# A change to a kernel

A Trainium2 kernel in raw Bass. Each change is traced through the code before it is run; then its result is given, and at the end why.

## The inputs

From the reference program:

~~~python
D_MODEL = 1024
BATCH = 1
SEQ = 512
DEPTH = 1
DEC_BATCH = 8
DEC_SEQ = 4
PAST_LEN = 2048
PAGE_SIZE = 128
HEAD_DIM = 64
N_SB_HEADS = 4
DIL_GROUPS = ((128, 1), (512, 4), (2048, 16))
N_DIL_GROUPS = 3
HEADS_PER_DIL_GROUP = 2
N_DIL_HEADS = N_DIL_GROUPS * HEADS_PER_DIL_GROUP
N_FOX_HEADS = 6
N_HEADS = N_SB_HEADS + N_DIL_HEADS + N_FOX_HEADS
N_KV_HEADS = N_SB_HEADS + N_FOX_HEADS
MIX_WIDTH = N_HEADS * HEAD_DIM
N_BRANCHES = 3
N_IN = 3 * MIX_WIDTH + N_FOX_HEADS + N_BRANCHES * D_MODEL
ATTN_SCALE = HEAD_DIM ** -0.5
ALIBI_MAX_EXP = 8.0
Q_BLOCK = 128
N_GROUPS = 4
EXPERTS_PER_GROUP = 4
N_EXPERTS = N_GROUPS * EXPERTS_PER_GROUP
TOP_K_FINE = 2
D_EXPERT = 256
N_MOD = 6
EPS = 1e-6
kernel_name = 'hybrid_sb_dilated_fox_hmoe_step'
~~~

The reference program's inputs, by name, type and shape:

~~~text
x_prompt: float32 [1, 512, 1024]
x_sample: float32 [8, 4, 1024]
cache_kv: float32 [160, 1, 128, 2, 10, 64]
cache_fox_logf: float32 [160, 1, 128, 6]
cache_dil1: float32 [8, 1, 128, 2, 2, 64]
cache_dil2: float32 [8, 1, 512, 2, 2, 64]
cache_dil3: float32 [8, 1, 2048, 2, 2, 64]
page_table: int32 [8, 16]
c_prompt: float32 [1, 1024]
c_sample: float32 [8, 1024]
norm1: float32 [1, 1024]
norm2: float32 [1, 1024]
w_mod: float32 [1, 1024, 6144]
b_mod: float32 [1, 6144]
w_in: float32 [1, 1024, 6150]
b_f: float32 [1, 6]
w_br_sb: float32 [1, 256, 1024]
w_br_dil: float32 [1, 128, 1024]
w_br_fox: float32 [1, 384, 1024]
w_o: float32 [1, 1024, 1024]
w_rg: float32 [1, 1024, 4]
b_rg: float32 [1, 4]
w_re: float32 [1, 1024, 16]
b_re: float32 [1, 16]
w1: float32 [1, 16, 1024, 256]
w3: float32 [1, 16, 1024, 256]
w2: float32 [1, 16, 256, 1024]
norm_f: float32 [1024]
~~~

## The kernel

This version passes the check below. Parts that the changes do not touch are left out, as marked.

~~~python
import numpy as np
import concourse.bass as bass
from concourse import mybir
from contextlib import ExitStack
F32 = mybir.dt.float32
I32 = mybir.dt.int32
ALU = mybir.AluOpType
ACT = mybir.ActivationFunctionType
AX = mybir.AxisListType.X
P = 128
D = 1024
KD = D // P
# ... lines 13 to 15 left out
TOK = SEQ + NB * NT
# ... lines 17 to 28 left out
DILATION = (1, 4, 16)
DIL_COLS = (256, 512, 512)
TOP = 2
CROWS = 64
OVER = 16
CHUNKS = NEXP + OVER
WSLOTS = 4
RING = 3
PAD_ROW = 4 * TOP * TOK
def const_table():
    parts, at = {}, 0
    r = np.arange(P)[:, None].astype(np.float64)
    c = np.arange(P)[None, :].astype(np.float64)
    tabs = {
        "ident": (r == c) * 1.0,
        "ones": np.ones((P, P)),
        "later_key": (r > c) * 1.0,
        "later_page": ((r > c) & (r // PAGES == c // PAGES)) * 1.0,
        "causal_add": np.where(c > r, NEG, 0.0),
        "strict_mul": (r < c) * 1.0,
    }
    for hh in range(2):
        for g in range(3):
            n = DIL_COLS[g]
            dist = r - (np.arange(n)[None, :] - (n - P))
            ok = (dist >= 0) & (dist % DILATION[g] == 0)
            if g == 0:
                ok &= dist <= 128
            tabs[f"dil{g}{hh}"] = np.where(ok, -SLOPES[g][hh] * dist, NEG)
    sd = np.zeros((P, 3, NT, 2))
    for g in range(3):
        for t in range(NT):
            for hh in range(2):
                dist = (128 + t - r[:, 0]) if g == 0 else DILATION[g] * (128 - r[:, 0])
                sd[:, g, t, hh] = np.where(dist <= 128 * DILATION[g], -SLOPES[g][hh] * dist, NEG)
    tabs["dil_past"] = sd.reshape(P, 24)
    nb = np.zeros((P, 64))
    sm = np.zeros((P, 16))
    for s in range(NT):
        for t in range(NT):
            for h in range(4):
                sm[s, 4 * h + t] = float(s < t)
            for h in range(NFOX):
                nb[s, 16 + 4 * h + t] = 0.0 if s <= t else NEG
            for g in range(3):
                for hh in range(2):
                    ok = (s <= t) if g == 0 else (s == t)
                    nb[s, 40 + 8 * g + 2 * t + hh] = -SLOPES[g][hh] * (t - s) if ok else NEG
    tabs["new_add"] = nb
    tabs["new_strict"] = sm
    sel = np.zeros((P, NFOX, P))
    for h in range(NFOX):
        sel[h, h] = 1.0
    tabs["pick_head"] = sel.reshape(P, NFOX * P)
    ids = np.zeros((P, 6 + P))
    ids[:, 0:5] = r + 128 * np.arange(5)
    ids[:, 5] = np.arange(P) // CROWS
    ids[:, 6:] = np.arange(P)
    tabs["moe_ids"] = ids
    tabs["fold"] = (np.arange(P)[:, None] % 32 == np.arange(32)[None, :]) * 1.0
    tabs["count4"] = np.tile(np.arange(4.0), (P, 5))
    for n, t in tabs.items():
        parts[n] = (at, at + t.shape[1])
        at += t.shape[1]
    return parts, np.concatenate([t for t in tabs.values()], axis=1).astype(np.float32)
SMALL = ("ident", "ones", "later_key", "later_page", "causal_add", "strict_mul", "dil_past", "new_add",
         "new_strict", "fold", "count4")
SERIES = {
    "forget_rows": ("lf_rowT", "lf_rowt", "lf_rows"),
    "past_steps": ("lf_tot", "lf_late", "lf_after", "lf_tr", "lf_past"),
    "own_keys": ("new_mm", "new_abs", "new_ln", "spn_ready", "new_a", "new_t", "new_exp", "new_ready",
                 "o_zero"),
# ... lines 101 to 107 stand in the diff
class Chain:
    def __init__(self, eng, sem):
        self.eng, self.sem, self.n, self.turn = eng, sem, 0, 0
    def __call__(self, ins):
        ins.then_inc(self.sem, 1)
        self.n += 1
        self.eng.wait_ge(self.sem, self.turn + self.n)
    def enter(self, i, per):
        self.turn, self.at, self.per = i * per, self.n, per
    def leave(self, turns):
        assert self.n - self.at == self.per, (self.n - self.at, self.per)
        self.turn, self.n = 0, self.at + turns * self.per
ARENA = 24128
def trunk_kernel(nc, I, O):
    parts, _ = const_table()
    ctx = ExitStack()
    with ctx:
        def sb(name, shape, dt=F32):
            return ctx.enter_context(nc.sbuf_tensor(name, shape, dt))
        sems = {}
        def sem(name):
            if name not in sems:
                sems[name] = ctx.enter_context(nc.semaphore(name))
            return sems[name]
        def done_at(name):
            for series, names in SERIES.items():
                if name in names:
                    return sem(series), names.index(name) + 1
        xT = sb("xT", [P, KD, TOK])
        hT = sb("hT", [P, KD, TOK])
        oT = sb("oT", [P, 6, TOK])
        modT = sb("modT", [P, 48, 9])
        vecT = sb("vecT", [P, 72])
        gainA = sb("gainA", [P, KD, 9])
        rstd = sb("rstd", [P, TOK])
        small = sb("small", [P, sum(parts[n][1] - parts[n][0] for n in SMALL)])
        wring = sb("wring", [P, 3, 4096])
        wr_sb = sb("wr_sb", [P, KD, 20])
        br_sb = sb("br_sb", [P, 20])
        qbd = sb("qbd", [P, NB, 64])
        wnew = sb("wnew", [NT, NB, 64])
        mnew = sb("mnew", [NT, NB, 32])
        spnew = sb("spnew", [NT, NB, 16])
        fox_past = sb("fox_past", [P, P, NFOX])
        ptab = sb("ptab", [1, P], I32)
        pidx = sb("pidx", [P, 1], I32)
        wf_sb = sb("wf_sb", [P, KD, NFOX])
        bf_sb = sb("bf_sb", [NFOX, 1])
        eps_sb = sb("eps_sb", [P, 1])
        ncn = sb("ncn", [NB * NT, NFOX])
        lfnew = sb("lfnew", [NT, NB, NFOX])
        arena = sb("arena", [P, ARENA])
        vs_d = nc.dram_tensor("v_sample_rows", [NB * NT, 1024], F32, kind="Internal").ap()
        h_d = nc.dram_tensor("expert_in_rows", [TOK, D], F32, kind="Internal").ap()
        y_d = nc.dram_tensor("expert_out_rows", [TOP * TOK, D], F32, kind="Internal").ap()
        gate_d = nc.dram_tensor("gate_tiles", [P, 24, TOK], F32, kind="Internal").ap()
        mod_d = nc.dram_tensor("mod_rows_late", [9, 4 * D], F32, kind="Internal").ap()
        nc_d = nc.dram_tensor("ncum_sample_rows", [NB * NT, NFOX], F32, kind="Internal").ap()
        cs = {}
        off = 0
        for n in SMALL:
            w = parts[n][1] - parts[n][0]
            cs[n] = small[:, off:off + w]
            off += w
        ident, ones, later_key, later_page = (cs[n] for n in ("ident", "ones", "later_key", "later_page"))
        def place(at, *shape):
            n = int(np.prod(shape))
            assert at + n <= ARENA, (at, shape)
            a = arena[:, at:at + n]
            if len(shape) == 2:
                a = a.rearrange("p (a b) -> p a b", b=shape[1])
            if len(shape) == 3:
# ... lines 180 to 254 left out
        gate_in = hT
# ... lines 256 to 262 left out
        flat_h = hT[:, :, :].rearrange("p a b -> p (a b)")
# ... lines 264 to 370 left out
        MODS = 4
# ... lines 372 to 386 left out
        def _(sp):
# ... lines 388 to 409 left out
            for c in range(MODS):
# ... lines 411 to 415 left out
            for t, (kind, c) in enumerate(MIXED):
                if t < 3:
                    sp.wait_ge(sem("w_used"), MODS - 2 + t)
# ... lines 419 to 421 left out
                chunk(MODS + t, (MODS + t) % 3, (wi if kind == "z" else wm)[:, 512 * c:512 * c + 512])
# ... lines 423 to 451 left out
            def shift_copy(g, b):
# ... lines 453 to 456 left out
                sp.dma_start(dst.rearrange("(s n) -> s n", s=16),
                             src.rearrange("(s n) -> s n", s=16)).then_inc(sem("shift"), 16)
# ... lines 459 to 606 left out
            sp.wait_ge(sem("shift"), 16 * 24)
# ... lines 608 to 644 left out
        def _(pool):
# ... lines 646 to 707 left out
            def settle():
                link(nc.gpsimd.tensor_tensor(carried[0:1, :], ones[0:1, 0:1], ones[0:1, 0:1], ALU.mult))
# ... lines 710 to 727 left out
                if c >= WSLOTS:
                    pool.wait_ge(sem("h_mm"), c - WSLOTS + 1)
                    pool.wait_ge(sem("y_mm"), c - WSLOTS + 1)
                    settle()
                for n, name in enumerate(("w1", "w3")):
                    pool.indirect_dma_start(
                        out=w13_at[slot][:, n, :], out_offset=None,
                        in_=I[name][0].rearrange("e (p k) f -> (e p) (k f)", p=P),
                        in_offset=bass.IndirectOffsetOnAxis(ap=w13_i[:, j:j + 1], axis=0),
                        bounds_check=NEXP * P - 1, oob_is_err=False).then_inc(sem(f"ld_e{slot}"), 16)
                for n in range(2):
                    pool.indirect_dma_start(
                        out=w2_at[slot][:, n, :], out_offset=None, in_=I["w2"][0].rearrange("e f d -> (e f) d"),
                        in_offset=bass.IndirectOffsetOnAxis(ap=w2_i[:, n, j:j + 1], axis=0),
                        bounds_check=NEXP * DE - 1, oob_is_err=False).then_inc(sem(f"ld_e{slot}"), 16)
            settle()
            gather(0)
            over_weights(1)
            for m in range(1, RING):
                gather(m)
            over_weights(3)
            for c in range(CHUNKS):
                scatter(c)
                if c % 2 == 0 and c // 2 + RING < CHUNKS // 2:
                    gather(c // 2 + RING)
                if c % 2 and c + WSLOTS < CHUNKS:
                    over_weights(c + WSLOTS)
        @block.tensor
        def _(pe):
            def mm(out, lhsT, rhs, start=True, stop=True, **k):
                return T.matmul(out, lhsT, rhs, start=start, stop=stop, **k)
            def mm_tokens(bank, lhsT, rhs, start, stop, rows=P):
                for s in range(2):
                    last = mm(psum[0:rows, bank + s, 0:HALF], lhsT, rhs[:, HALF * s:HALF * s + HALF], start, stop)
                return last
            pe.wait_ge(sem("ld_const"), 16 * 6)
            pe.wait_ge(sem("ld_c"), 16 * 6)
            pe.wait_ge(*done_at("c_silu"))
            for k in range(KD):
                T.transpose(banks[7][:, 9 * k:9 * k + 9], c_tmp[0:9, 128 * k:128 * k + 128], ident[0:9, 0:9])
            T.transpose(banks[7][:, 128:200], rows72[0:72, :], ident[0:72, 0:72]).then_inc(sem("c_steps"), 1)
            pe.wait_ge(sem("ld_x"), 32)
            for k in range(KD):
                if k >= 4:
                    pe.wait_ge(sem("x_evD" if k % 2 else "x_evA"), (k - 4) // 2 + 1)
                for i in range(4):
                    last = T.transpose(banks[k % 4][:, 128 * i:128 * i + 128], xin[:, i, 128 * k:128 * k + 128], ident)
                last.then_inc(sem("x_t"), 1)
            for k in range(KD):
                last = T.transpose(banks[4][:, 32 * k:32 * k + 32], xin[0:32, 4, 128 * k:128 * k + 128],
                                   ident[0:32, 0:32])
            last.then_inc(sem("x_t"), 1)
            def mod_chunk(u, bank):
                for r in range(2):
                    for q in range(4):
                        k = 2 * q + r
                        last = mm(banks[bank][32 * q:32 * q + 32, :], cT[:, k, :],
                                  wring[:, u, 512 * k:512 * k + 512], r == 0, r == 1, skip_group_check=True)
                last.then_inc(sem("w_used"), 1)
            def mod_fold(u, bank):
                mm(banks[bank][0:9, :], cs["fold"][:, 0:9], mod_rows[:, u, :]).then_inc(sem("mod_t"), 1)
            def mod_turn(u, bank):
                for j in range(4):
                    last = T.transpose(banks[bank][:, 128 * j:128 * j + 128], mod_rows[:, u, 128 * j:128 * j + 128], ident)
                last.then_inc(sem("mod_t"), 1)
            pe.wait_ge(*done_at("cT_ready"))
            pe.wait_ge(sem("x_evA"), 4)
            pe.wait_ge(sem("x_evD"), 4)
            for c in range(MODS):
                if c >= 3:
                    pe.wait_ge(sem("mod_ev"), c - 2)
                pe.wait_ge(sem(f"ld_w{c % 3}"), 16 * (c // 3 + 1))
                mod_chunk(c % 3, c % 3)
# ... lines 801 to 814 stand in the diff
            def fold_late():
                for c in folds:
                    pe.wait_ge(sem("mod_rows"), c + 1)
                    mod_fold(c % 3, 4 + c % 3)
                folds.clear()
            for t, (kind, c) in enumerate(MIXED):
                slot = (MODS + t) % 3
                pe.wait_ge(sem(f"ld_w{slot}"), 16 * ((MODS + t) // 3 + 1))
                if kind == "m":
                    pe.wait_ge(sem("mod_ev"), c - 2)
                    mod_chunk(slot, 4 + c % 3)
                    folds.append(c)
                    continue
                for j in range(4):
                    n = 4 * c + j
                    if n >= 2:
                        pe.wait_ge(sem("z_ev"), n - 1)
                    for k in range(KD):
                        w = wring[:, slot, 512 * k + 128 * j:512 * k + 128 * j + 128]
                        last = mm_tokens(2 * (n % 2), w, hT[:, k, :], k == 0, k == KD - 1)
                    last.then_inc(sem("z_mm"), 1)
                    if j == 0:
                        fold_late()
            fold_late()
            pe.wait_ge(sem("ld_f"), 32)
            pe.wait_ge(sem("mod_ev"), 12)
            for k in range(KD):
                last = mm_tokens(4, wf_sb[:, k, :], hT[:, k, :], k == 0, k == KD - 1, NFOX)
            last.then_inc(sem("f_steps"), 1)
            pe.wait_ge(*done_at("lf_tot"))
            mm(banks[7][:, 0:NFOX], later_page, lf_tot[:, 0, :]).then_inc(sem("past_steps"), 1)
            def gate_unit(u):
                t, half = u // 2, u % 2
                c = t // 2
                if u % 4 == 0:
                    slot, turn = gate_slot(c), (c - 1) // 3
                    pe.wait_ge(sem(f"ld_w{slot if c else 2}"), 16 * (7 + (turn + (slot == 2) if c else 0)))
                if u >= 4:
                    pe.wait_ge(sem("gate_ev"), u - 1)
                for k in range(KD):
                    last = mm(banks[gate_bank(u)][:, 0:HALF], gate_w[gate_slot(c)][:, k, 128 * (t % 2):128 * (t % 2) + 128],
                              hT[:, k, HALF * half:HALF * half + HALF], k == 0, k == KD - 1)
                last.then_inc(sem("gate_mm"), 1)
            pe.wait_ge(sem("z_ev"), 24)
            for u in FIRST:
                gate_unit(u)
            pe.wait_ge(*done_at("lf_after"))
            pe.wait_ge(sem("mod_ev"), 12)
            for h in range(NFOX):
                dst = banks[0][:, 128 * h:128 * h + 128] if h < 4 else banks[1][:, 128 * (h - 4):128 * (h - 3)]
                last = T.transpose(dst, lf_scan[:, h, :], ident)
            last.then_inc(sem("past_steps"), 1)
            pe.wait_ge(*done_at("lf_rowT"))
            for i in range(4):
                T.transpose(banks[6][:, 6 * i:6 * i + 6], logfT[0:6, 128 * i:128 * i + 128], ident[0:6, 0:6])
            T.transpose(banks[6][0:32, 24:30], logfT[0:6, SEQ:TOK], ident[0:6, 0:6])
            T.transpose(banks[6][0:32, 32:38], ncumT[0:6, SEQ:TOK], ident[0:6, 0:6]).then_inc(sem("forget_rows"), 1)
            pe.wait_ge(*done_at("lf_past"))
            for i in range(5):
                n = P if i < 4 else 32
                for g in range(4):
                    if i:
                        pe.wait_ge(sem("kt_ev" if g < 2 else "vt_ev"), 2 * (i - 1) + g % 2 + 1)
                    elif g >= 2:
                        pe.wait_ge(sem("gate_ev"), g - 1)
                    for j in range(4):
                        last = T.transpose(banks[g][0:n, 128 * j:128 * j + 128],
                                           zT[:, 8 + 4 * g + j, 128 * i:128 * i + n], ident)
                    last.then_inc(sem("kv_t"), 1)
            pe.wait_ge(sem("kt_ev"), 10)
            pe.wait_ge(sem("vt_ev"), 10)
            pe.wait_ge(*done_at("lf_rows"))
# ... lines 887 to 894 left out
            for h in range(4):
# ... lines 896 to 902 left out
                for n, kt in enumerate((3, 2, 1, 0)):
# ... lines 904 to 907 left out
                    for k2 in range(kt + 1, 4):
                        last = mm(bk[:, 128 * k2:SEQ], ones, sb_sp[h % 2][:, k2, 128 * k2:SEQ], False, k2 == 3)
# ... lines 910 to 1051 left out
            def column_max_back(i, b0):
                pe.wait_ge(sem("dg_ready"), i * 2 + (b0 + 1))
                mm(banks[6][:, 128:160], ones[0:32, :], s_dg[0:32, b0 % 2, :]).then_inc(sem("m_b"), 1)
            def sticks(i, b0):
# ... lines 1056 to 1059 left out
                mm(a, ones, s_y[:, 16:272], False, False)
                mm(a.rearrange("p (a b) -> p a b", b=16), ones[0:NT, :],
                   s_sn[0:NT, b0 % 2, :].unsqueeze(1).to_broadcast([NT, PAGES, 16]), False, True).then_inc(sem("a_mm"), 1)
            def sums(i, b0):
                pe.wait_ge(sem("r_ready"), i * 2 + (b0 + 1))
                mm(banks[6][:, 160:192], ones, s_r[:, b0 % 2, :], True, False)
                mm(banks[6][:, 160:192], ones[0:NT, :], s_rn[0:NT, b0 % 2, :], False, True).then_inc(sem("l_mm"), 1)
# ... lines 1067 to 1140 left out
            for n in range(GATES):
# ... lines 1142 to 1145 left out
                for k in kts:
                    last = mm_tokens(2 * (n % 4), wbr[:, k, 128 * m:128 * m + 128], oT[:, k, :], k == kts[0], k == kts[-1])
# ... lines 1148 to 1217 left out
            rb = r_b.rearrange("p i e -> p (i e)")
            mm(banks[1][:, 0:80], cs["strict_mul"], rb)
            last = mm(banks[1][:, 80:160], ones, rb)
            last.then_inc(sem("routing"), 1)
            pe.wait_ge(*done_at("onehot_ready"))
            for n in range(10):
                r = rows_of(n // TOP)
                last = mm(banks[7][:, 0:3 * CHUNKS], slot_oh[0:r, n, :], pay_c[0:r, n, :], n == 0, n == 9)
            last.then_inc(sem("routing"), 1)
            def turn_rows(c):
                m = c // 2
                pe.wait_ge(sem(f"ld_g{m % RING}"), 16 * (m // RING + 1))
                if c >= 2:
                    pe.wait_ge(sem("xg_ev"), c - 1)
                r = slice(CROWS * (c % 2), CROWS * (c % 2) + CROWS)
                for k in range(KD):
                    last = T.transpose(banks[c % 2][:, CROWS * k:CROWS * k + CROWS],
                                       xrow[r, m % RING, 128 * k:128 * k + 128], ident[r, r])
                last.then_inc(sem("xg_t"), 1)
            def hidden(c):
                slot = c % WSLOTS
                pe.wait_ge(sem("xg_ev"), c + 1)
                pe.wait_ge(sem(f"ld_e{slot}"), (64 if c % 2 else 48) * (c // WSLOTS + 1))
                if c >= 2:
                    pe.wait_ge(sem("hid_ready"), c - 1)
                for k in range(KD):
                    for side in range(2):
                        f0 = DE * k + P * side
                        last = mm(banks[2 + c % 2][CROWS * side:CROWS * side + CROWS, 0:256],
                                  xg[:, c % RING, CROWS * k:CROWS * k + CROWS], w13_at[slot][:, :, f0:f0 + P],
                                  k == 0, k == KD - 1, skip_group_check=True)
                last.then_inc(sem("h_mm"), 1)
            def turn_hidden(c):
                pe.wait_ge(sem("hid_ready"), c + 1)
                if c:
                    pe.wait_ge(sem("hidT_ev"), c)
                T.transpose(banks[4][:, 0:P], hidr[:, c % RING, :], ident).then_inc(sem("hid_t"), 1)
            def outputs(c):
                pe.wait_ge(sem("hidT_ev"), c + 1)
                if c >= 2:
                    pe.wait_ge(sem("yc_ev"), c - 1)
                for k in range(2):
                    for side in range(2):
                        last = mm(banks[5 + c % 2][CROWS * side:CROWS * side + CROWS, :],
                                  hidT[:, c % RING, CROWS * k:CROWS * k + CROWS],
                                  w2_at[c % WSLOTS][:, k, 512 * side:512 * side + 512],
                                  k == 0, k == 1, skip_group_check=True)
                last.then_inc(sem("y_mm"), 1)
            turn_rows(0)
            turn_rows(1)
            for c in range(CHUNKS):
                hidden(c)
                if c:
                    outputs(c - 1)
                if c + 2 < CHUNKS:
                    turn_rows(c + 2)
                turn_hidden(c)
            outputs(CHUNKS - 1)
        @block.scalar
        def _(act):
            link = Chain(act, sem("act_own"))
            def f(out, in_, fn, **k):
                return A.activation(out, in_, fn, **k)
            A.preload_act_table_set("natural_log_exp_and_others")
            act.wait_ge(sem("ld_c"), 16 * 6)
            f(c_tmp[0:9, :], c_raw[0:9, :], ACT.Exp, scale=-1.0).then_inc(sem("c_steps"), 1)
            for k in range(0, KD, 2):
                act.wait_ge(sem("x_t"), k + 1)
                A.copy(xT[:, k, 0:SEQ], banks[k % 4]).then_inc(sem("x_evA"), 1)
            def squares(updated=None):
                for k in range(KD):
                    if updated:
# ... lines 1290 to 1295 stand in the diff
                             bias=modT[:, shift + k, 0:1])
                last.then_inc(sem("h_ready"), 1)
            def norm_root(n):
                act.wait_ge(sem("ss"), n + 1)
                link(f(as_halves(rstd[:, :]), halves(5), ACT.Ln, scale=1.0 / D, bias=eps_sb[:, 0:1]))
                f(rstd[:, :], rstd[:, :], ACT.Exp, scale=-0.5).then_inc(sem("rs"), 1)
            act.wait_ge(sem("x_evD"), 4)
            act.wait_ge(sem("x_evD"), 5)
# ... lines 1304 to 1314 stand in the diff
                    act.wait_ge(sem("w_used"), c + 1)
                    act.wait_ge(sem("mod_t"), c - 2)
                    A.copy(mod_rows[:, c % 3, :], banks[4 + c % 3]).then_inc(sem("mod_rows"), 1)
                    continue
                for n in range(4 * c, 4 * c + 4):
                    act.wait_ge(sem("z_mm"), n + 1)
                    A.copy(as_halves(zT[:, n, :]), halves(2 * (n % 2))).then_inc(sem("z_ev"), 1)
            act.wait_ge(*done_at("f_abs"))
            link(f(fscr[0:NFOX, 2, :], fscr[0:NFOX, 1, :], ACT.Exp))
            f(fscr[0:NFOX, 3, :], fscr[0:NFOX, 2, :], ACT.Ln, bias=1.0).then_inc(sem("f_steps"), 1)
            def gate_out(u):
                t, half = u // 2, u % 2
                n = t // STAGE
                act.wait_ge(sem("gate_mm"), u + 1)
                if n >= 2 and u % (2 * STAGE) == 0:
                    act.wait_ge(sem(f"st_g{n % 2}"), 16 * (n // 2))
                A.copy(gate_st[:, t % (2 * STAGE), HALF * half:HALF * half + HALF], banks[gate_bank(u)][:, 0:HALF]
                       ).then_inc(sem("gate_ev"), 1)
            for u in FIRST:
                gate_out(u)
            for i in range(5):
                n = P if i < 4 else 32
                for g in range(2):
                    act.wait_ge(sem("kv_t"), 4 * i + g + 1)
                    A.copy(ktok[i][0:n, 512 * g:512 * g + 512], banks[g][0:n, :]).then_inc(sem("kt_ev"), 1)
            def stick_logs(h):
                tmp = sb_tmp[h % 2]
                for kt in range(4):
                    c = slice(128 * kt, SEQ)
                    act.wait_ge(sem("sb_abs"), 4 * h + kt + 1)
                    link(f(tmp[:, kt, c], tmp[:, kt, c], ACT.Exp))
                    f(tmp[:, kt, c], tmp[:, kt, c], ACT.Ln, bias=1.0).then_inc(sem("sb_ln"), 1)
            stick_logs(0)
            for h in range(4):
                if h < 3:
                    stick_logs(h + 1)
                for u in STICK[h]:
                    gate_out(u)
                for n, kt in enumerate((3, 2, 1, 0)):
                    zm = sb_zm[h % 2][:, kt, 128 * kt:SEQ]
                    act.wait_ge(sem("sba_read"), 4 * h + n + 1)
                    f(zm, zm, ACT.Exp).then_inc(sem("sb_exp"), 1)
                act.wait_ge(sem("sbo_mm"), h + 1)
                o = 64 * (h % 2)
                A.copy(oT[o:o + 64, h // 2, 0:SEQ], banks[6][o:o + 64, :]).then_inc(sem("sbo_ev"), 1)
            for h in range(NFOX):
                act.wait_ge(sem("nck_mm"), h + 1)
                A.copy(nck[h], banks[2 + h]).then_inc(sem("nck_ev"), 1)
            def weights(n):
                act.wait_ge(sem("mx_ready"), n + 1)
                s = sc_sb[:, n % 3, 0:units[n]["cols"]]
                f(s, s, ACT.Exp, bias=rowst[:, 1, n % 3:n % 3 + 1],
                  accum_out=rowst[:, 2, n % 3:n % 3 + 1]).then_inc(sem("ex"), 1)
            def own_logs():
                act.wait_ge(*done_at("new_abs"))
                link(f(own_ln[0:NT, :, :], own_ln[0:NT, :, :], ACT.Exp))
                f(own_ln[0:NT, :, :], own_ln[0:NT, :, :], ACT.Ln, bias=1.0).then_inc(sem("own_keys"), 1)
            def own_weights():
                act.wait_ge(*done_at("new_t"))
                f(wnew[:, :, 0:16], wnew[:, :, 0:16], ACT.Exp).then_inc(sem("own_keys"), 1)
            weights(0)
            weights(1)
            for n, u in enumerate(units):
                if n == 1:
                    own_logs()
                if n == 5:
                    own_weights()
                if n + 2 < NU:
                    weights(n + 2)
                gate_out(FILL[n][0])
                for tg in range(u["tg0"], u["tg1"]):
                    if tg % 2:
                        group_out(act, n, tg, A.copy, "tg_evA")
# ... lines 1388 to 1466 left out
            for n in range(1, 5):
                h2_stats(n)
                h2_turned(n - 1)
            h2_turned(4)
            act.wait_ge(*done_at("rt_sub"))
            f(r_ge, r_ge, ACT.Exp).then_inc(sem("rt_act"), 1)
            act.wait_ge(*done_at("rt_d"))
            f(r_w2, r_w2, ACT.Exp).then_inc(sem("rt_act"), 1)
            def features_out(c):
                act.wait_ge(sem("xg_t"), c + 1)
                if c >= RING:
                    act.wait_ge(sem("h_mm"), c - RING + 1)
                A.copy(xg[:, c % RING, :], banks[c % 2]).then_inc(sem("xg_ev"), 1)
            def gate_half(c):
                act.wait_ge(sem("h_mm"), c + 1)
                if c >= RING:
                    act.wait_ge(sem("hid_ready"), c - RING + 1)
                f(sil[:, c % RING, :], banks[2 + c % 2][:, 0:P], ACT.Silu).then_inc(sem("sil_ready"), 1)
            def hidden_out(c):
                act.wait_ge(sem("hid_t"), c + 1)
                if c >= RING:
                    act.wait_ge(sem("y_mm"), c - RING + 1)
                A.copy(hidT[:, c % RING, :], banks[4][:, 0:P]).then_inc(sem("hidT_ev"), 1)
            features_out(0)
            features_out(1)
            for c in range(CHUNKS):
                gate_half(c)
                if c + 2 < CHUNKS:
                    features_out(c + 2)
                hidden_out(c)
            A.preload_act_table_set("natural_log_exp_and_others")
            for n in range(5):
                act.wait_ge(sem("xo_ev"), n + 6)
                row_stats(n, 5)
        @block.vector
        def _(dve):
            link = Chain(dve, sem("dve_own"))
            def tt(out, a, b, op):
                return V.tensor_tensor(out, a, b, op)
            def ts(out, a, s1, s2, op0, op1=None):
                if op1 is None:
                    return V.tensor_scalar(out, a, s1, None, op0)
                return V.tensor_scalar(out, a, s1, s2, op0, op1)
            def stt(out, a, s, b, op0, op1):
                return V.scalar_tensor_tensor(out=out, in0=a, scalar=s, in1=b, op0=op0, op1=op1)
            V.memset(eps_sb[:, :], EPS)
            V.memset(cT, 0.0)
            V.memset(lf_one, 1.0)
            link(V.memset(qbd[:, :, :], 0.0))
            dve.wait_ge(*done_at("c_e"))
            link(ts(c_tmp[0:9, :], c_tmp[0:9, :], 1.0, None, ALU.add))
            link(V.reciprocal(c_tmp[0:9, :], c_tmp[0:9, :]))
            tt(c_tmp[0:9, :], c_tmp[0:9, :], c_raw[0:9, :], ALU.mult).then_inc(sem("c_steps"), 1)
            dve.wait_ge(*done_at("c_t"))
            V.tensor_copy(vecT[:, :], banks[7][:, 128:200])
            V.tensor_copy(cT[:, :, 0:9], banks[7][:, 0:72].rearrange("p (k n) -> p k n", n=9)).then_inc(sem("c_steps"), 1)
            dve.wait_ge(*done_at("cT_ready"))
            for k in range(1, KD, 2):
                dve.wait_ge(sem("x_t"), k + 1)
                V.tensor_copy(xT[:, k, 0:SEQ], banks[k % 4]).then_inc(sem("x_evD"), 1)
            dve.wait_ge(sem("x_t"), KD + 1)
            V.tensor_copy(xT[:, :, SEQ:TOK], banks[4][:, 0:256].rearrange("p (k n) -> p k n", n=32)
                          ).then_inc(sem("x_evD"), 1)
            dve.wait_ge(sem("ld_lf"), 16)
            for h in range(NFOX):
                last = V.tensor_tensor_scan(lf_scan[:, h, :], lf_one, lf_page[:, :, h], 0.0, ALU.mult, ALU.add)
            link(last)
            V.tensor_copy(lf_tot[:, 0, :], lf_scan[:, :, P - 1]).then_inc(sem("past_steps"), 1)
            dve.wait_ge(*done_at("lf_tot"))
            def mod_out(bank, j):
                parts4 = banks[bank].rearrange("p (j q n) -> p j n q", q=4, n=32)[:, :, 0:9, :]
                link(V.tensor_reduce(modT[:, j, :], parts4, AX, ALU.add))
                bm = vecT[:, j].unsqueeze(2).to_broadcast([P, 4, 9])
# ... lines 1540 to 1560 stand in the diff
            gain(0, 0, 48)
            modulate(0, 0)
            for c in range(MODS, 12):
                dve.wait_ge(sem("mod_t"), c + 1)
                dve.wait_ge(sem("ld_bm"), 64 * (c // 4))
                mod_sum(4 + c % 3, c % 4).then_inc(sem("mod_ev"), 1)
            dve.wait_ge(*done_at("f_mm"))
            dve.wait_ge(sem("ld_f"), 32)
            y, ya, yl = fscr[0:NFOX, 0, :], fscr[0:NFOX, 1, :], fscr[0:NFOX, 3, :]
            dve.wait_ge(sem("st_modrows"), 128)
            link(ts(as_halves(y), halves(4, NFOX), bf_sb[:, 0:1], None, ALU.add))
            stt(ya, y, -1.0, y, ALU.mult, ALU.min).then_inc(sem("f_steps"), 1)
            dve.wait_ge(*done_at("f_ln"))
            link(stt(logfT[0:NFOX, :], y, 0.0, yl, ALU.min, ALU.subtract))
            link(V.memset(ya, 1.0))
            V.tensor_tensor_scan(ncumT[0:NFOX, 0:SEQ], ya[:, 0:SEQ], logfT[0:NFOX, 0:SEQ], 0.0, ALU.mult, ALU.subtract)
            lfs = logfT[0:NFOX, SEQ:TOK].rearrange("p (b t) -> p b t", t=NT)
            ncs = ncumT[0:NFOX, SEQ:TOK].rearrange("p (b t) -> p b t", t=NT)
            last = link(ts(ncs[:, :, 0], lfs[:, :, 0], -1.0, None, ALU.mult))
            for t in range(1, NT):
                last = tt(ncs[:, :, t], ncs[:, :, t - 1], lfs[:, :, t], ALU.subtract)
                if t < NT - 1:
                    link(last)
            last.then_inc(sem("forget_rows"), 1)
            dve.wait_ge(*done_at("lf_rowT"))
            dve.wait_ge(*done_at("lf_late"))
            link(tt(lf_tot[:, 1, :], lf_tot[:, 0, :], banks[7][:, 0:NFOX], ALU.add))
            for h in range(NFOX):
                last = ts(lf_scan[:, h, :], lf_scan[:, h, :], -1.0, lf_tot[:, 1, h:h + 1], ALU.mult, ALU.add)
            last.then_inc(sem("past_steps"), 1)
            dve.wait_ge(*done_at("lf_tr"))
            V.tensor_copy(fox_past[:, :, 0:4].rearrange("p a h -> p h a"),
                          banks[0].rearrange("p (h a) -> p h a", h=4))
            V.tensor_copy(fox_past[:, :, 4:6].rearrange("p a h -> p h a"),
                          banks[1][:, 0:256].rearrange("p (h a) -> p h a", h=2)).then_inc(sem("past_steps"), 1)
            dve.wait_ge(*done_at("lf_rowt"))
            V.tensor_copy(lf_tok[:, 0:4, :], banks[6][:, 0:24].rearrange("p (i h) -> p i h", h=6))
            V.tensor_copy(lf_tok[0:32, 4, :], banks[6][0:32, 24:30])
            V.tensor_copy(ncn[:, :], banks[6][0:32, 32:38]).then_inc(sem("forget_rows"), 1)
            dve.wait_ge(sem("z_ev"), 24)
            for j, tile in enumerate(PAIR_TILES):
                for hh in range(2):
                    r = slice(64 * hh, 64 * hh + 64)
                    V.tensor_copy(qbd[r, :, 8 * j + 4 * hh:8 * j + 4 * hh + 4],
                                  zT[r, tile, SEQ:TOK].rearrange("p (b t) -> p b t", t=NT))
            for g in range(3):
                for hh in range(2):
                    r = slice(64 * hh, 64 * hh + 64)
                    last = V.tensor_copy(qbd[r, :, 40 + 8 * g + hh:48 + 8 * g:2],
                                         zT[r, 2 + g, SEQ:TOK].rearrange("p (b t) -> p b t", t=NT))
            last.then_inc(sem("qbd_ready"), 1)
            for i in range(5):
                n = P if i < 4 else 32
                for g in range(2):
                    dve.wait_ge(sem("kv_t"), 4 * i + g + 3)
                    V.tensor_copy(vtok[0:n, i, 512 * g:512 * g + 512], banks[2 + g][0:n, :]
                                  ).then_inc(sem("vt_ev"), 1)
            def stick_scores(h):
                zm, tmp = sb_zm[h % 2], sb_tmp[h % 2]
                if h >= 2:
                    dve.wait_ge(sem("sbo_mm"), h - 1)
                for kt in range(4):
                    c = slice(128 * kt, SEQ)
                    dve.wait_ge(sem("sbz_mm"), 4 * h + kt + 1)
                    ts(zm[:, kt, c], banks[kt][:, c], SCALE, None, ALU.mult).then_inc(sem("sbz_read"), 1)
                    dve.wait_ge(sem("sbz_read"), 4 * h + kt + 1)
                    stt(tmp[:, kt, c], zm[:, kt, c], -1.0, zm[:, kt, c], ALU.mult, ALU.min
                        ).then_inc(sem("sb_abs"), 1)
            stick_scores(0)
            for h in range(4):
                if h < 3:
                    stick_scores(h + 1)
                spl, zm, tmp = sb_sp[h % 2], sb_zm[h % 2], sb_tmp[h % 2]
                for kt in range(4):
                    c, dg = slice(128 * kt, SEQ), slice(128 * kt, 128 * kt + 128)
                    dve.wait_ge(sem("sb_ln"), 4 * h + kt + 1)
                    link(stt(spl[:, kt, c], zm[:, kt, c], 0.0, tmp[:, kt, c], ALU.max, ALU.add))
# ... lines 1638 to 1658 left out
            def logits(n):
# ... lines 1660 to 1663 left out
                for s, (tile, k0, cols, at) in enumerate(u["subs"]):
# ... lines 1665 to 1672 left out
                    stt(sc[:, at:at + cols], banks[c % 2][:, 0:cols], SCALE, bias, ALU.mult, ALU.add
# ... lines 1674 to 1681 left out
            def own_logits():
# ... lines 1683 to 1687 left out
                stt(own_ln[0:NT, :, :], wnew[:, :, 0:16], -1.0, wnew[:, :, 0:16], ALU.mult, ALU.min
                    ).then_inc(sem("own_keys"), 1)
                link(stt(wnew[:, :, 16:64], nv[:, :, 16:64], SCALE,
# ... lines 1691 to 1695 left out
            def own_softplus():
                dve.wait_ge(*done_at("new_ln"))
                link(stt(spnew[:, :, :], wnew[:, :, 0:16], 0.0, own_ln[0:NT, :, :], ALU.max, ALU.add))
# ... lines 1699 to 1730 left out
            def read_scores(i, b0, n):
# ... lines 1732 to 1742 left out
                else:
                    bias = cs["dil_past"]
                    last = stt(s_dl[:, par, 0:8], banks[5][:, 0:8], SCALE, bias[:, 0:8], ALU.mult, ALU.add)
                    for g in (1, 2):
                        for hh in range(2):
                            a = 32 * g + hh
                            c = slice(8 * g + hh, 8 * g + 8, 2)
                            last = stt(s_dl[:, par, c], banks[5][:, a:a + 391:130], SCALE, bias[:, c],
                                       ALU.mult, ALU.add)
                last.then_inc(sem("s_read"), 1)
            def start_softmax(i, b0):
# ... lines 1754 to 1756 left out
                stt(s_y[:, 0:256], z, -1.0, z, ALU.mult, ALU.min).then_inc(sem("z_abs"), 1)
# ... lines 1758 to 1766 left out
            def softplus(i, b0):
                z = s_w[:, b0 % 2, 0:256]
                dve.wait_ge(sem("z_ln"), i * 2 + (b0 + 1))
                link(stt(s_sp[:, 0:256], z, 0.0, s_y[:, 0:256], ALU.max, ALU.add))
# ... lines 1771 to 1881 left out
            for i in (0, 4):
                r = rows_of(i)
                last = stt(mod_row(2, i), mod_row(2, i), 1.0, rowtmp_n2[0:r, :], ALU.add, ALU.mult)
# ... lines 1885 to 1897 left out
            def normed_rows(n):
# ... lines 1899 to 1905 left out
                link(stt(h, x1(i), rs_col[0:r, i:i + 1], mod_row(2, i), ALU.mult, ALU.mult))
# ... lines 1907 to 1936 left out
            def first_max(val, mx, oh):
                link(V.tensor_reduce(mx, val, AX, ALU.max))
                link(tt(r_t, val, wide(mx), ALU.is_ge))
                link(stt(r_t, r_t, -100.0, count4, ALU.mult, ALU.add))
# ... lines 1941 to 1949 left out
            link(stt(r_es, r_oh1, NEG, r_es, ALU.mult, ALU.add))
# ... lines 1951 to 1963 left out
            link(stt(r_gg, r_w2, 1.0, r_gg, ALU.add, ALU.mult))
# ... lines 1965 to 1975 left out
            link(stt(r_over, row_ids[:, 1:9].unsqueeze(1).to_broadcast([P, NEXP, 8]), float(CROWS),
                     r_tot[:, 5, :].unsqueeze(2).to_broadcast([P, NEXP, 8]), ALU.mult, ALU.is_lt))
            link(V.tensor_reduce(r_n, r_over, AX, ALU.add))
            link(V.tensor_tensor_scan(r_end, ones[:, 0:NEXP], r_n, 0.0, ALU.mult, ALU.add))
# ... lines 1980 to 1997 left out
            link(stt(r_s, r_q, -float(CROWS), r_s, ALU.mult, ALU.add))
# ... lines 1999 to 2002 left out
            link(stt(r_ch, r_ch, 2.0, r_p1, ALU.mult, ALU.subtract))
            link(stt(r_ch, r_q, 1.0, r_ch, ALU.is_lt, ALU.mult))
# ... lines 2005 to 2021 left out
            def gated(c):
                dve.wait_ge(sem("sil_ready"), c + 1)
                stt(hidr[:, c % RING, :], banks[2 + c % 2][:, P:2 * P], gate_t[:, c:c + 1], sil[:, c % RING, :],
# ... lines 2025 to 2035 left out
            def last_rows(i):
                n = rows_of(i)
                dve.wait_ge(sem("rs"), i + 7)
                stt(orow[0:n, i, :], x1(i), rs_col[0:n, 5 + i:6 + i], normf_rows[0:n, :], ALU.mult, ALU.mult
# ... lines 2040 to 2071 left out
~~~

## The check

Each version is built for the chip and then run in the instruction-level simulator with its race detector on. The run must end, and the outputs must be finite and agree with the reference within bounds. A version can fail by a data race, a semaphore race, a deadlock, NaN or inf, wrong values, a read of memory that it has not written, or a refusal by the build. The simulator fills memory that was never written with NaN and refuses most reads of bytes that still belong to an earlier tile.

## Change 1, to the kernel above

~~~diff
--- before.py
+++ after.py
@@ -101,7 +101,7 @@
     "routing": ("comb_ready", "rank_mm", "exp_id", "onehot_ready", "slots_mm", "slots_ready"),
     "rt_dve": ("rt_sub", "rt_d"),
     "rt_act": ("rt_exp", "rt_dexp"),
-    "c_steps": ("c_e", "c_silu", "c_t", "cT_ready"),
+    "c_steps": ("c_e", "c_silu", "c_t", "cT_ready", "gain_ready"),
     "f_steps": ("f_mm", "f_abs", "f_ln"),
     "xs_steps": ("xs_mm", "xs_part", "xs_fold"),
 }
@@ -801,14 +801,13 @@
                 if c:
                     pe.wait_ge(sem("mod_rows"), c)
                     mod_turn((c - 1) % 3, (c - 1) % 3)
+                for k in ((0, 1, 2), (3, 4, 5), (6, 7), ())[c]:
+                    pe.wait_ge(sem("sq"), k + 1)
+                    last = mm_tokens(5, ones, hT[:, k, :], k == 0, k == KD - 1)
+                    if k == KD - 1:
+                        last.then_inc(sem("ss"), 1)
             pe.wait_ge(sem("mod_rows"), MODS)
             mod_turn((MODS - 1) % 3, (MODS - 1) % 3)
-            def norm_sums(n):
-                for k in range(KD):
-                    pe.wait_ge(sem("sq"), KD * n + k + 1)
-                    last = mm_tokens(5, ones, hT[:, k, :], k == 0, k == KD - 1)
-                last.then_inc(sem("ss"), 1)
-            norm_sums(0)
             pe.wait_ge(sem("h_ready"), 2)
             pe.wait_ge(sem("mod_ev"), MODS)
             folds = []
@@ -1290,6 +1289,7 @@
                         act.wait_ge(updated, k + 1)
                     f(hT[:, k, :], xT[:, k, :], ACT.Square).then_inc(sem("sq"), 1)
             def gain_and_shift(n, shift):
+                act.wait_ge(*done_at("gain_ready"))
                 for k in range(KD):
                     act.wait_ge(sem("x_normed"), KD * n + k + 1)
                     last = f(hT[:, k, 0:SEQ], hT[:, k, 0:SEQ], ACT.Identity, scale=gainA[:, k, 0:1],
@@ -1304,11 +1304,12 @@
             act.wait_ge(sem("x_evA"), 4)
             squares()
             for c in range(MODS):
+                if c == MODS - 1:
+                    norm_root(0)
                 act.wait_ge(sem("w_used"), c + 1)
                 if c >= 3:
                     act.wait_ge(sem("mod_t"), c - 2)
                 A.copy(mod_rows[:, c % 3, :], banks[c % 3]).then_inc(sem("mod_rows"), 1)
-            norm_root(0)
             gain_and_shift(0, 0)
             for kind, c in MIXED:
                 if kind == "m":
@@ -1540,21 +1541,24 @@
                 return tt(modT[:, j, :], modT[:, j, :], bm, ALU.add)
             def gain(n, shift, norm):
                 bn = vecT[:, norm:norm + 8].unsqueeze(2).to_broadcast([P, KD, 9])
-                link(stt(gainA[:, :, :], modT[:, shift + 8:shift + 16, :], 1.0, bn, ALU.add, ALU.mult))
+                stt(gainA[:, :, :], modT[:, shift + 8:shift + 16, :], 1.0, bn, ALU.add, ALU.mult
+                    ).then_inc(sem("c_steps"), 1)
+                dve.wait_ge(*done_at("gain_ready"))
             def normed(n):
                 dve.wait_ge(sem("rs"), n + 1)
                 for k in range(KD):
                     tt(hT[:, k, :], xT[:, k, :], rstd[:, :], ALU.mult).then_inc(sem("x_normed"), 1)
+            def modulate(n, shift):
                 dve.wait_ge(sem("x_normed"), KD * (n + 1))
-            def modulate(n, shift):
-                normed(n)
                 hs = hT[:, :, SEQ:TOK].rearrange("p k (b t) -> p k b t", t=NT)
                 link(tt(hs, hs, gainA[:, :, 1:9].unsqueeze(3).to_broadcast([P, KD, NB, NT]), ALU.mult))
                 tt(hs, hs, modT[:, shift:shift + 8, 1:9].unsqueeze(3).to_broadcast([P, KD, NB, NT]), ALU.add
                    ).then_inc(sem("h_ready"), 1)
             def mod_sum(bank, u):
                 return tt(bm_rows[0:9, u, :], banks[bank][0:9, :], bm_rows[0:9, u, :], ALU.add)
-            for c in range(4):
+            for c in range(MODS):
+                if c == MODS - 1:
+                    normed(0)
                 dve.wait_ge(sem("mod_t"), c + 1)
                 mod_out(c % 3, slice(4 * c, 4 * c + 4)).then_inc(sem("mod_ev"), 1)
             dve.wait_ge(sem("mod_ev"), 4)
~~~

### Trace

1. Hunks in order.
 - `SERIES["c_steps"]` gains `"gain_ready"`, so `done_at("gain_ready")` is (c_steps, 5).
 - Tensor queue: `norm_sums(0)` goes. Its 8 k-steps into banks 5 and 6 are spread over the `MODS` loop, with `ss` still incremented at k = 7.
 - Scalar queue: `gain_and_shift` first waits on `gain_ready`. `norm_root(0)` moves from after the loop to the head of trip c = 3.
 - Vector queue: `gain` increments `c_steps` and waits for it instead of using `link`. `normed` loses its trailing `x_normed` wait, which now opens `modulate`. `normed(0)` moves to the head of trip c = 3.

2. Is c_steps = 5 exactly the gain? Increments: Exp `c_e` 1, multiply `c_silu` 2, the transposes into bank 7 `c_t` 3, the copy into `cT` 4, then `gain` 5. The printed code calls `gain(0, 0, 48)` once. The tensor queue waits for 2 and 4, the vector queue for 1, 3 and 4. The fifth increment follows `dve.wait_ge(sem("mod_ev"), 4)`. That depends on `mod_t`, hence on tensor work issued after `pe.wait_ge(*done_at("cT_ready"))`. No earlier printed wait can be met by the new increment.

3. Tensor loop by hand, MODS = 4.
 - c=0: chunk into bank 0, then k = 0, 1, 2 with sq >= 1, 2, 3.
 - c=1: chunk into bank 1, mod_rows >= 1, turn into bank 0, then k = 3, 4, 5.
 - c=2: chunk into bank 2, mod_rows >= 2, turn into bank 1, then k = 6, 7, and `ss` becomes 1.
 - c=3: mod_ev >= 1, chunk into bank 0, mod_rows >= 3, turn into bank 2, empty tuple.
 - After the loop: mod_rows >= 4, turn into bank 0.
 All eight k are covered once. `start` is true only at k = 0 and `stop` only at k = 7.

4. Can the interleaved chunks or transposes damage the open sums? The Trainium skill's PSUM page gives the `first_mm` clearing as one 2 KiB bank by the quadrants written. Chunks and turns touch banks 0, 1 and 2; the sums hold banks 5 and 6. HALF is 544/2 = 272 columns, 1088 bytes, inside one bank each. The two groups lie in separate banks, so neither clears the other, and the partial sums survive.

5. Who else holds banks 5 and 6 in that span? Input transposes used banks 0 to 3, 4 and 7. Bank 4 may still be read by the vector copy that makes x_evD 5, but no new write goes there. The late chunks use `4 + c % 3`, so c = 4 writes bank 5. They come after `pe.wait_ge(sem("h_ready"), 2)`, which follows `rs`, hence the scalar read of `halves(5)`. That overlap is closed.

6. Deadlock? Scalar queue: eight squares, copies c = 0, 1, 2 (w_used 1, 2, 3), then `norm_root(0)` waits ss >= 1. That comes from tensor trip 2, which needs mod_rows 2, sq 8 and weight load 2, all available without the root. The root is followed by w_used >= 4 from tensor trip 3, which needs mod_ev >= 1. The vector queue gives that in its trip 0 from mod_t 1, a turn in tensor trip 1. The cycle would need tensor trip 2 to depend on copy 3; it does not.

7. Vector queue: trips 0 and 1 need mod_t 1 and 2. Trip 2 needs mod_t 3, the turn in tensor trip 3, fed by mod_rows 3, which the scalar queue gives before the root. Then `normed(0)` needs rs >= 1, which depends on ss only. Trip 3 needs mod_t 4, which needs scalar copy 3 after the root. The scalar queue does not wait on x_normed until after copy 3. The queues all advance.

8. Can `normed(0)` overwrite squares in `hT` still being read? The `ss` increment sits on the last matmul into bank 6; the skill's tensor page says matmuls complete in program order, so all 16 reads are done. The scalar Ln waits for `ss`, the linked Exp increments `rs`, and the vector queue waits for it. The squares finished before each `sq`. `rstd` is complete at `rs`.

9. Moved reads of `gainA` and `modT`. Previously x_normed implied gain; now normalising precedes it. The scalar read of `gainA[:, k, 0:1]` and of `modT[:, shift + k, 0:1]` comes after `act.wait_ge(*done_at("gain_ready"))`. `gain` itself is issued after mod_ev >= 4, when all four `modT` slices are written. Both operands are therefore covered.

10. Vector neighbours. `gain` writes `gainA` and the queue waits c_steps >= 5 before `modulate` reads it. `modulate` waits x_normed >= 8 before touching columns SEQ:TOK of `hT`. The scalar queue writes only 0:SEQ, after each x_normed k + 1, so the two byte ranges are disjoint. Between `normed` and `modulate`, `mod_out` touches `modT`, `vecT` and bank 0 only.

11. Banks 0 to 2: tensor chunk 3 rewrites bank 0 after mod_ev >= 1, after the vector read. Scalar copy 3 rewrites `mod_rows` slot 0 after mod_t >= 1. The z matmuls still wait mod_ev >= 4. These waits are untouched.

12. Other effects of the removal. `norm_sums` had the printed caller `norm_sums(0)` only; lines 887 to 1217 are partly left out, so another caller cannot be excluded by sight. The printed later norms use `row_stats`, `h2_stats` and `rs` counts, whose totals are unchanged. `dve_own` loses one count, but `Chain` numbers itself and loop assertions compare differences. `normed`, `norm_root` and `MODS` are defined before their uses. `eps_sb` was set before x_evD increments, which the scalar queue still awaits. Operand kinds and memories are unchanged.

13. Forecast: no printed fault remains. The riskiest access is the scalar read of `gainA` and `modT` now that x_normed precedes the gain; `act.wait_ge(*done_at("gain_ready"))` closes it. The early overwrite of `hT` is closed by ss then rs. The version should pass.

Verdict before the run: it passes the check (chance of passing: 92 in 100).

### Result

The version passed the check. It also gave the right result on a Trainium2 chip.

## Why change 1 passed

A near version read memory that it had not written, or went out of bounds:

~~~text
RuntimeError: Attempt to read data for sbuf tensor gainA (id: 11) accessed memory that's uninitialized
~~~

From that version to this one:

~~~diff
--- before.py
+++ after.py
@@ -102,5 +102,5 @@
     "rt_dve": ("rt_sub", "rt_d"),
     "rt_act": ("rt_exp", "rt_dexp"),
-    "c_steps": ("c_e", "c_silu", "c_t", "cT_ready"),
+    "c_steps": ("c_e", "c_silu", "c_t", "cT_ready", "gain_ready"),
     "f_steps": ("f_mm", "f_abs", "f_ln"),
     "xs_steps": ("xs_mm", "xs_part", "xs_fold"),
@@ -1290,4 +1290,5 @@
                     f(hT[:, k, :], xT[:, k, :], ACT.Square).then_inc(sem("sq"), 1)
             def gain_and_shift(n, shift):
+                act.wait_ge(*done_at("gain_ready"))
                 for k in range(KD):
                     act.wait_ge(sem("x_normed"), KD * n + k + 1)
@@ -1541,5 +1542,7 @@
             def gain(n, shift, norm):
                 bn = vecT[:, norm:norm + 8].unsqueeze(2).to_broadcast([P, KD, 9])
-                link(stt(gainA[:, :, :], modT[:, shift + 8:shift + 16, :], 1.0, bn, ALU.add, ALU.mult))
+                stt(gainA[:, :, :], modT[:, shift + 8:shift + 16, :], 1.0, bn, ALU.add, ALU.mult
+                    ).then_inc(sem("c_steps"), 1)
+                dve.wait_ge(*done_at("gain_ready"))
             def normed(n):
                 dve.wait_ge(sem("rs"), n + 1)
~~~

The risky spot is the scalar queue's read of `gainA[:, k, 0:1]` in `gain_and_shift`. Before the change `gain(0, 0, 48)` was issued and linked before `normed`, so `x_normed` >= 1 also meant that `gainA` was written. Now `normed(0)` sits at the head of the vector queue's trip c = 3, ahead of the last `mod_out` and of `gain`, and `x_normed` no longer says that `gainA` was written.

`act.wait_ge(*done_at("gain_ready"))` restores the order. `gain_ready` is the fifth name of `c_steps`, and its increment rides on the `stt` that writes `gainA`, itself issued after `mod_ev` >= 4, so `modT` is ready too.

The near version has neither the scalar wait nor the increment: `gain` used `link`, which orders only the vector queue. Its message, an uninitialized read of `gainA`, fits the scalar activation passing `x_normed` alone. The message names the tensor but not the reader; the scalar queue is the likely one, since `gain` and `modulate` stay ordered on the vector queue.

The deciding rule comes from the code: a semaphore vouches only for what was finished before its increment. The chip run of this version gave the right result; the near version on a chip is not run.

The trace in hindsight. The forecast was right, and step 9 decided it: it saw that "normalising precedes" the gain now and closed both operands with the `gain_ready` wait, which is the place where the near version broke. Recounted: `c_steps` reaches 5 at the gain; the split 3 + 3 + 2 covers eight k; 272 columns are 1088 bytes; 16 matmuls feed the sums. Step 12 left open whether unprinted lines call `norm_sums` again; the passing build and run settle that no missing name is reached. The wait order in steps 6 and 7 is confirmed by a run that ended.

To carry over. When a producer's increment is moved ahead of another write that its waiters also relied on, list every operand those waiters read, here `gainA` and `modT` behind `x_normed`, and find for each a wait whose increment follows its write.
